# A change to a kernel

A Trainium2 kernel in Tile. Each change is traced through the code before it is run; then its result is given, and at the end why.

## The inputs

From the reference program:

~~~python
D_MODEL = 1024
BATCH = 1
SEQ = 2048
DEPTH = 2
DENSE_HEAD_DIM = 128
N_FOX_HEADS = 4
N_SB_HEADS = 4
FOX_W = N_FOX_HEADS * DENSE_HEAD_DIM
SB_W = N_SB_HEADS * DENSE_HEAD_DIM
EVEN_WIDTH = FOX_W + SB_W
EVEN_SIZES = (FOX_W, FOX_W, FOX_W, N_FOX_HEADS, SB_W, SB_W, SB_W, EVEN_WIDTH)
EVEN_IN = sum(EVEN_SIZES)
DIL_HEAD_DIM = 64
DILATED_PAIRS = ((128, 1), (512, 4), (2048, 16))
N_DIL_GROUPS = len(DILATED_PAIRS)
N_DIL_HEADS = 8
DIL_W = N_DIL_GROUPS * N_DIL_HEADS * DIL_HEAD_DIM
ODD_WIDTH = N_DIL_HEADS * DIL_HEAD_DIM
ODD_SIZES = (DIL_W, DIL_W, DIL_W, ODD_WIDTH)
ODD_IN = sum(ODD_SIZES)
Q_BLOCK = 128
RMS_EPS = 1e-6
N_EVEN = (DEPTH + 1) // 2
N_ODD = DEPTH // 2
kernel_name = "hybrid_fox_stickbreak_dilated_gated"
_drawn_inputs = setup_inputs
def setup_inputs(seed: int = 0) -> dict:
    key = jax.random.key(seed)
    ks = jax.random.split(key, 13)
    f32 = jnp.float32
    x = jax.random.normal(ks[0], (BATCH, SEQ, D_MODEL), f32)
    even_norm = 1.0 + 0.02 * jax.random.normal(ks[1], (N_EVEN, D_MODEL), f32)
    even_w_in = jax.random.normal(ks[2], (N_EVEN, D_MODEL, EVEN_IN), f32) * D_MODEL ** -0.5
    even_b_f = (jnp.linspace(1.0, 4.0, N_FOX_HEADS, dtype=f32)[None, :]
                + 0.1 * jax.random.normal(ks[3], (N_EVEN, N_FOX_HEADS), f32))
    even_q_gain = 1.0 + 0.02 * jax.random.normal(ks[4], (N_EVEN, DENSE_HEAD_DIM), f32)
    even_k_gain = 1.0 + 0.02 * jax.random.normal(ks[5], (N_EVEN, DENSE_HEAD_DIM), f32)
    even_w_out = jax.random.normal(ks[6], (N_EVEN, EVEN_WIDTH, D_MODEL), f32) * EVEN_WIDTH ** -0.5
    odd_norm = 1.0 + 0.02 * jax.random.normal(ks[7], (N_ODD, D_MODEL), f32)
    odd_w_in = jax.random.normal(ks[8], (N_ODD, D_MODEL, ODD_IN), f32) * D_MODEL ** -0.5
    odd_q_gain = 1.0 + 0.02 * jax.random.normal(ks[9], (N_ODD, DIL_HEAD_DIM), f32)
    odd_k_gain = 1.0 + 0.02 * jax.random.normal(ks[10], (N_ODD, DIL_HEAD_DIM), f32)
    odd_w_out = jax.random.normal(ks[11], (N_ODD, ODD_WIDTH, D_MODEL), f32) * ODD_WIDTH ** -0.5
    return {"x": x, "even_norm": even_norm, "even_w_in": even_w_in, "even_b_f": even_b_f,
            "even_q_gain": even_q_gain, "even_k_gain": even_k_gain, "even_w_out": even_w_out,
            "odd_norm": odd_norm, "odd_w_in": odd_w_in, "odd_q_gain": odd_q_gain,
            "odd_k_gain": odd_k_gain, "odd_w_out": odd_w_out}
def setup_inputs(seed=0):
    import zlib
    import numpy as np
    out = dict(_drawn_inputs(seed))
    spreads = {}
    factors = {'even_norm': 5.184,
     'even_q_gain': 8.0,
     'even_k_gain': 8.0,
     'odd_norm': 8.0,
     'odd_q_gain': 8.0,
     'odd_k_gain': 8.0}
    for name, (base, spread) in spreads.items():
        noise = np.random.default_rng([zlib.crc32(name.encode()), seed]).standard_normal(out[name].shape)
        drawn = base * np.exp(spread * noise) if base else spread * noise
        out[name] = __import__('jax').numpy.asarray(drawn.astype(out[name].dtype))
    for name, factor in factors.items():
        out[name] = (out[name] * factor).astype(out[name].dtype)
    return out
~~~

## The kernel

This version passes the check below.

~~~python
import itertools
from contextlib import ExitStack
import concourse.bass as bass
import concourse.tile as tile
from concourse import mybir
from concourse._compat import with_exitstack
F32 = mybir.dt.float32
F32R = mybir.dt.float32r
BF = mybir.dt.bfloat16
AF = mybir.ActivationFunctionType
OP = mybir.AluOpType
AX = mybir.AxisListType
PSUM = bass.MemoryType.PSUM
DRAM = bass.MemoryType.DRAM
P = 128
S = 2048
D = 1024
KT = D // P
CH = 512
NCH = S // CH
TPC = CH // P
NTT = S // P
EPS = 1e-6
NEG = -1e30
GROUPS = ((128, 1), (512, 4), (2048, 16))
HEADS = 8
HD = 64
HG = 4
HW = HG * HD
UW = HW + 2 * HG
TABLE = "natural_log_exp_and_others"
class K:
    def __init__(self, ctx, tc):
        self.tc, self.nc = tc, tc.nc
        pool = lambda c, **a: c.enter_context(tc.tile_pool(reuse_waits="tile", **a))
        self.pool = pool
        self.consts = pool(ctx, name="consts", bufs=1)
        self.small = pool(ctx, name="small", bufs=3)
        self.bigs = pool(ctx, name="big", bufs=8)
        self.wps = pool(ctx, name="wp", bufs=4)
        self.raws = pool(ctx, name="raw", bufs=4)
        self.ws = pool(ctx, name="w", bufs=1)
        self.hs = pool(ctx, name="h", bufs=1)
        self.cs = pool(ctx, name="c", bufs=4)
        self.psum = ctx.enter_context(tc.tile_pool(name="psum", bufs=1, space=PSUM))
        self.dram = ctx.enter_context(tc.tile_pool(name="scratch", bufs=1, space=DRAM))
    def table(self):
        self.tc.keep_in_program_order(self.nc.scalar.preload_act_table_set(TABLE))
    def big(self, shape, dt=F32, name="big"):
        return self.bigs.tile(shape, dt, name=name, tag="big")
    def w4(self, shape, dt=F32, name="w4", tag="x"):
        return self.ws.tile(shape, dt, name=name, tag=tag, bufs=XB if tag == "x" else 1)
    def c2(self, shape=(P, CH), dt=F32, name="c2", tag="c"):
        return self.cs.tile(list(shape), dt, name=name, tag=tag, bufs={"c": 4, "res": 4}.get(tag, 2))
    def ps(self, tag, name="ps"):
        return self.psum.tile([P, CH], F32, name=name, tag=tag, bufs=4)
    def split(self, hi, lo, src, hi_on="act", lo_on="dve", scale=None):
        nc = self.nc
        if scale is not None:
            nc.scalar.activation(hi, src, AF.Copy, scale=scale)
            nc.vector.scalar_tensor_tensor(lo, src, scale, hi.bitcast(F32), op0=OP.mult, op1=OP.subtract)
            return
        if hi_on == "act":
            nc.scalar.activation(hi, src, AF.Copy)
        elif hi_on == "pool":
            nc.gpsimd.tensor_scalar(hi, src, 1.0, 1.0, op0=OP.mult, op1=OP.mult)
        else:
            nc.vector.tensor_copy(hi, src)
        (nc.vector if lo_on == "dve" else nc.gpsimd).tensor_tensor(lo, src, hi.bitcast(F32), op=OP.subtract)
    def mm3(self, out, a, b, start, stop):
        mm = self.nc.tensor.matmul
        mm(out, a[0], b[0], start=start, stop=False)
        mm(out, a[0], b[1], start=False, stop=False)
        mm(out, a[1], b[0], start=False, stop=stop)
    def rstd(self, ss, n, width):
        nc, sm = self.nc, self.small
        ms = sm.tile([P, n], F32, name="ms", tag=f"ms{n}")
        nc.vector.tensor_scalar(ms, ss, 1.0 / width, EPS, op0=OP.mult, op1=OP.add)
        lg = sm.tile([P, n], F32, name="lg", tag=f"lg{n}")
        nc.scalar.activation(lg, ms, AF.Ln)
        r = sm.tile([P, n], F32, name="r", tag=f"r{n}")
        nc.scalar.activation(r, lg, AF.Exp, scale=-0.5)
        t = sm.tile([P, n], F32, name="t", tag=f"t{n}")
        nc.vector.tensor_tensor(t, r, r, op=OP.mult)
        nc.vector.tensor_tensor(t, t, ms, op=OP.mult)
        nc.vector.tensor_scalar(t, t, -0.5, 1.5, op0=OP.mult, op1=OP.add)
        r2 = sm.tile([P, n], F32, name="r2", tag=f"r2{n}")
        nc.vector.tensor_tensor(r2, r, t, op=OP.mult)
        return r2
    def norms(self, cs, n, width):
        nc = self.nc
        ss = self.small.tile([P, len(cs) * n], F32, name="ss", tag=f"ss{n}")
        for g, c in enumerate(cs):
            sq = self.c2([P, n, width], name="sq")
            nc.scalar.activation(sq.rearrange("p a b -> p (a b)"), c, AF.Square)
            nc.vector.tensor_reduce(ss[:, g * n:(g + 1) * n], sq, axis=AX.X, op=OP.add)
        return self.rstd(ss, len(cs) * n, width).rearrange("p (g n) -> p g n", g=len(cs))
    def normalise(self, x):
        nc = self.nc
        ss = self.small.tile([P, 1], F32, name="ssx")
        nc.scalar.activation(self.c2([P, D], BF, name="junk"), x, AF.Square, accum_out=ss)
        nc.scalar.activation(x, x, AF.Copy, scale=self.rstd(ss, 1, D))
    def transposed(self, x, gain, dst, done=None):
        for z in range(2):
            pt = self.ps("t")
            for j in range(4):
                self.nc.tensor.transpose(pt[:, j * P:(j + 1) * P], x[:, (z * 4 + j) * P:(z * 4 + j + 1) * P], self.ident)
            d = dst(z)
            for j in range(4):
                c = z * 4 + j
                self.nc.scalar.activation(d[:, j], pt[:, j * P:(j + 1) * P], AF.Copy, scale=gain[:, c:c + 1])
            if done:
                done(z, d)
    def transpose_to(self, T, src, t, gain):
        nc = self.nc
        x = self.w4([P, D], name="xt")
        nc.sync.dma_start(x, src[t * P:(t + 1) * P, :])
        yield
        self.normalise(x)
        yield
        self.transposed(x, gain, lambda z: self.c2([P, 4, P], name="te"),
                        lambda z, d: nc.sync.dma_start(T[:, z * 4:(z + 1) * 4, t * P:(t + 1) * P], d))
A11, A12, S2, S3, S1, A22, S4 = range(7)
ROUND = S // 2
URGENT = 100
XB = 3
class Weights:
    def __init__(self, k, panels):
        self.k, self.ready = k, []
        self.loads = ((w, seg, i, q) for i, (w, seg) in enumerate(panels) for q in ("11", "21", "12", "22"))
        self.raw = {}
        self.loaded = 0
        self.gen = self.prepare(panels)
    def load(self, upto):
        nc = self.k.nc
        while self.loaded < upto:
            self.loaded += 1
            nxt = next(self.loads, None)
            if nxt is None:
                return
            w, seg, i, q = nxt
            n = sum(c[1] for c in seg[0])
            raw = self.k.raws.tile([P, 4, n], F32, name="wraw", tag="raw")
            rows = slice(0, CH) if q[0] == "1" else slice(CH, D)
            at = 0
            for c0, m in seg[int(q[1]) - 1]:
                nc.sync.dma_start(raw[:, :, at:at + m], w[rows, c0:c0 + m].rearrange("(k p) n -> p k n", p=P))
                at += m
            self.raw[i, q] = raw
    def prepare(self, panels):
        k, nc = self.k, self.k.nc
        for i, (w, seg) in enumerate(panels):
            n = sum(c[1] for c in seg[0])
            self.load(4 * i + 4)
            b11, b21, b12, b22 = [self.raw.pop((i, q)) for q in ("11", "21", "12", "22")]
            tt = lambda e, o, x, y, op, s: e.tensor_tensor(o[:, s], x[:, s], y[:, s], op=op)
            for j, (src, work) in enumerate((
                (b11, ()), (b21, ()),
                (b11, ((nc.gpsimd, b12, b22, b12, OP.subtract), (nc.gpsimd, b11, b12, b11, OP.add))),
                (b12, ()),
                (b11, ((nc.gpsimd, b21, b21, b11, OP.subtract), (nc.gpsimd, b11, b22, b11, OP.subtract))),
                (b21, ()), (b22, ()),
            )):
                for h in range(2):
                    s = slice(2 * h, 2 * h + 2)
                    for args in work:
                        tt(*args, s)
                    t = k.wps.tile([P, 2, 2, n], F32R, name="wop", tag="wp")
                    k.split(t[:, :, 0], t[:, :, 1], src[:, s], "act", "pool" if j in (1, 3, 5) else "dve")
                    self.ready.append(t)
                    yield
                if j >= 3:
                    self.load(4 * i + 2 + j)
    def ahead(self, n):
        while len(self.ready) < n and next(self.gen, "end") != "end":
            pass
    def get(self):
        self.ahead(3)
        return self.ready.pop(0)
def panel(k, A, W, mode, emit, tick, after=None, n=256):
    nc = k.nc
    ng = 4 if n > 256 else 2
    pairs = 4 // ng
    width = CH if n == 256 else n
    def product(j):
        banks = [k.ps("s" if ng == 2 or j % 2 else "t") for _ in range(ng)]
        a = A[j]
        for h in range(2):
            w = W.get()
            for g, bank in enumerate(banks):
                for p in range(1 if mode == "d" else pairs):
                    t = slice((g * pairs + p) * P, (g * pairs + p + 1) * P)
                    for i in range(2):
                        kk = 2 * h + i
                        x = [a[:, kk, z] if mode == "d" else a[:, kk, z, t] for z in range(2)]
                        y = [w[:, i, z, g * P:(g + 1) * P] if mode == "d" else w[:, i, z] for z in range(2)]
                        out = bank if mode == "d" else bank[:, p * n:(p + 1) * n]
                        k.mm3(out, *((y, x) if mode == "d" else (x, y)), p == kk == 0, kk == 3 and (mode == "d" or p == pairs - 1))
            tick()
        if after:
            after(j)
        return [bank[:, :width] for bank in banks]
    def plus(out, x, y):
        with k.tc.high_priority(URGENT):
            for g in range(ng):
                nc.vector.tensor_tensor(out[g], x[g], y[g], op=OP.add)
    def result(block, half, x, y):
        cs = []
        for g in range(ng):
            c = k.c2(name="c", tag="res")[:, :width]
            with k.tc.high_priority(URGENT):
                nc.vector.tensor_tensor(c, x[g], y[g], op=OP.add)
            cs.append(c)
        emit(block, half, cs)
    def kept(name):
        t = k.w4([P, ng, width], name=name, tag=name)
        return [t[:, g] for g in range(ng)]
    u, u3 = kept("u"), kept("u3")
    y = product(A11)
    with k.tc.high_priority(URGENT):
        for g in range(ng):
            nc.scalar.activation(u[g], y[g], AF.Copy)
    result(0, 0, u, product(A12))
    plus(u, u, product(S2))
    plus(u3, u, product(S3))
    y = product(S1)
    result(1, 1, u3, y)
    plus(u, u, y)
    result(1, 0, u3, product(A22))
    result(0, 1, u, product(S4))
def left(k, T, r, A, staged=True):
    nc = k.nc
    tt = lambda o, a, b, op, e=None: (e or nc.vector).tensor_tensor(o, a, b, op=op)
    sub, plus = OP.subtract, OP.add
    def new(name):
        t = k.big([P, 4, 2, CH], F32R, name=name)
        A.append(t)
        return t
    def put(t, kk, src):
        k.split(t[:, kk, 0], t[:, kk, 1], src, "act", "dve")
    tags = itertools.cycle(("ld", "q", "pT") if staged else ("c",))
    def piece(block, kk):
        c = k.c2(name="lp", tag=next(tags))
        t0 = r * ROUND + block * CH
        nc.sync.dma_start(c, T[:, kk, t0:t0 + CH])
        return c
    half = lambda t, kk: [t[:, kk, z].bitcast(F32) for z in range(2)]
    if staged:
        F = k.big([P, KT, CH], name="stage")
        for z in range(2):
            nc.sync.dma_start(F[:, z * 4:(z + 1) * 4], T[:, z * 4:(z + 1) * 4, r * ROUND:r * ROUND + CH])
    for z, name in enumerate(("A11", "A12")):
        t = new(name)
        for kk in range(4):
            put(t, kk, F[:, z * 4 + kk] if staged else piece(0, z * 4 + kk))
        yield
    t = new("S2")
    for kk in range(4):
        l21, s = piece(1, kk), piece(1, 4 + kk)
        tt(s, l21, s, plus, nc.gpsimd if kk % 2 else None)
        if staged:
            tt(s, s, F[:, kk], sub)
            tt(F[:, 4 + kk], F[:, 4 + kk], s, sub, nc.gpsimd)
            tt(F[:, kk], F[:, kk], l21, sub, nc.gpsimd if kk % 2 else None)
        else:
            for h in half(A[A11], kk):
                tt(s, s, h, sub)
        put(t, kk, s)
    yield
    t = new("S3")
    for kk in range(4):
        if staged:
            s = F[:, kk]
        else:
            s = piece(1, kk)
            hi, lo = half(A[A11], kk)
            tt(s, hi, s, sub)
            tt(s, s, lo, plus)
        put(t, kk, s)
    yield
    t = new("S1")
    for kk in range(4):
        l21, s = piece(1, kk), piece(1, 4 + kk)
        tt(s, l21, s, plus, nc.gpsimd if kk % 2 else None)
        put(t, kk, s)
    yield
    t = new("A22")
    for kk in range(4):
        put(t, kk, piece(1, 4 + kk))
    yield
    t = new("S4")
    for kk in range(4):
        if staged:
            s = F[:, 4 + kk]
        else:
            s = k.c2(name="lp")
            hi, lo = half(A[A12], kk)
            h2, l2 = half(A[S2], kk)
            tt(s, hi, h2, sub)
            tt(s, s, lo, plus)
            tt(s, s, l2, sub)
        put(t, kk, s)
    yield
def left_direct(k, x, A):
    nc = k.nc
    tt = lambda o, a, b, op: nc.vector.tensor_tensor(o, a, b, op=op)
    def load(t):
        xt = k.w4([P, D], name="xt", tag={2: "u", 3: "u3"}.get(t, "x"))
        for z in range(2):
            nc.sync.dma_start(xt[:, z * CH:(z + 1) * CH], x[t * P:(t + 1) * P, z * CH:(z + 1) * CH])
        xs[t] = xt
    def tile(t, F):
        if TPC <= t + 2 < 2 * TPC:
            load(t + 2)
        i = slice(t % TPC * P, (t % TPC + 1) * P)
        xt = xs.pop(t)
        k.normalise(xt)
        k.transposed(xt, k.ge, lambda z: F[:, z * 4:(z + 1) * 4, i])
        return i
    def put(j, i, src, hi_on="pool"):
        k.split(A[j][:, :, 0, i], A[j][:, :, 1, i], src, hi_on, "dve")
    xs = {}
    for t in range(TPC):
        load(t)
    yield
    fa = k.big([P, KT, CH], name="fa")
    A.extend([None] * 7)
    new = lambda *js: [A.__setitem__(j, k.big([P, 4, 2, CH], F32R, name=f"A{j}")) for j in js]
    new(A11, A12)
    for t in range(TPC):
        i = tile(t, fa)
        put(A11, i, fa[:, :4, i])
        put(A12, i, fa[:, 4:, i])
    fb = k.big([P, KT, CH], name="fb")
    new(S2)
    for t in range(TPC):
        i = tile(TPC + t, fb)
        s = k.c2([P, 4, P], name="s2")
        tt(s, fb[:, :4, i], fb[:, 4:, i], OP.add)
        tt(s, s, fa[:, :4, i], OP.subtract)
        put(S2, i, s)
        tt(fa[:, 4:, i], fa[:, 4:, i], s, OP.subtract)
    for j, src in ((S3, fa[:, :4]), (S1, fb[:, :4]), (A22, fb[:, 4:]), (S4, fa[:, 4:])):
        new(j)
        for kk in range(4):
            if j == S3:
                tt(fa[:, kk], fa[:, kk], fb[:, kk], OP.subtract)
            if j == S1:
                tt(fb[:, kk], fb[:, kk], fb[:, 4 + kk], OP.add)
            k.split(A[j][:, kk, 0], A[j][:, kk, 1], src[:, kk], "act", "dve")
def constants(k, cp, even_norm, odd_norm, even_b_f, even_q_gain, even_k_gain, odd_q_gain, odd_k_gain):
    nc, cs = k.nc, k.consts
    jp = cp.tile([P, P], F32, name="jp", tag="c")
    nc.gpsimd.iota(jp, pattern=[[1, P]], base=0, channel_multiplier=-1,
                   allow_small_or_imprecise_dtypes=True)
    k.ident = cs.tile([P, P], F32, name="ident")
    nc.vector.tensor_scalar(k.ident, jp, 0.0, None, op0=OP.is_equal)
    k.identb = cs.tile([P, P], BF, name="identb")
    nc.vector.tensor_scalar(k.identb, jp, 0.0, None, op0=OP.is_equal)
    k.after = cs.tile([P, P], BF, name="after")
    nc.vector.tensor_scalar(k.after, jp, 0.0, NEG, op0=OP.is_gt, op1=OP.mult)
    k.notbefore = cs.tile([P, P], BF, name="notbefore")
    nc.vector.tensor_scalar(k.notbefore, jp, 0.0, NEG, op0=OP.is_ge, op1=OP.mult)
    k.blocks = cs.tile([P, P], F32, name="blocks")
    nc.gpsimd.memset(k.blocks, 0.0)
    for h in range(4):
        b = slice(h * 32, (h + 1) * 32)
        nc.vector.tensor_scalar(k.blocks[b, b], jp[b, b], 0.0, None, op0=OP.is_gt)
    with nc.allow_non_contiguous_dma(reason="small vectors"):
        for name, src in (("ge", even_norm), ("go", odd_norm)):
            t = cs.tile([P, KT], F32, name=name)
            nc.sync.dma_start(t, src.rearrange("o (k p) -> p (o k)", p=P))
            setattr(k, name, t)
        for name, src in (("gq", even_q_gain), ("gk", even_k_gain)):
            t = cs.tile([P, 1], F32, name=name)
            nc.sync.dma_start(t, src.rearrange("o p -> p o"))
            setattr(k, name, t)
        k.bf = cs.tile([P, 4], F32, name="bf")
        nc.sync.dma_start(k.bf, even_b_f.to_broadcast([P, 4]))
        for name, src in (("oq", odd_q_gain), ("ok", odd_k_gain)):
            t = cs.tile([P, HD], F32, name=name)
            nc.sync.dma_start(t, src.to_broadcast([P, HD]))
            setattr(k, name, t)
    nc.vector.tensor_scalar(k.gq, k.gq, float(P) ** -0.5, None, op0=OP.mult)
    nc.vector.scalar_tensor_tensor(k.oq, k.oq, float(HD) ** -0.5, k.ok, op0=OP.mult, op1=OP.mult)
    k.dist = cs.tile([P, 2, P], F32, name="dist")
    far = cp.tile([P, P], F32, name="far", tag="c")
    for b in range(2):
        nc.vector.tensor_scalar(far, jp, 0.0, -NEG, op0=OP.is_lt if b == 0 else OP.is_gt, op1=OP.mult)
        nc.vector.tensor_scalar(k.dist[:, b], jp, -1.0, float(P) * (1 - b), op0=OP.mult, op1=OP.add)
        nc.vector.tensor_tensor(k.dist[:, b], k.dist[:, b], far, op=OP.max)
def each(emit):
    def run(block, half, cs):
        for g, c in enumerate(cs):
            emit(block, half, g, c)
    return run
class Pace:
    def __init__(self):
        self.jobs, self.count, self.every = [], 0, 1
    def add(self, *gens):
        self.jobs.extend(gens)
    def step(self):
        while self.jobs:
            if next(self.jobs[0], "end") != "end":
                return
            self.jobs.pop(0)
    def __call__(self):
        self.count += 1
        if self.count % self.every == 0:
            self.step()
    def finish(self):
        while self.jobs:
            self.step()
def staggered(gens):
    gens, flight = iter(gens), []
    while True:
        flight = [g for g in flight if next(g, "end") != "end"]
        g = next(gens, None)
        if g is not None:
            next(g)
            flight.append(g)
        elif not flight:
            return
        yield
def even_projection(k, x, w, first, first_left):
    tc, nc = k.tc, k.nc
    c2, dr = k.c2, k.dram
    k.fT = {n: dr.tile([P, 4, 2, S], F32R, name=f"f{n}T") for n in "qk"}
    k.sT = {n: dr.tile([P, 4, 2, S], F32R, name=f"s{n}T") for n in "qk"}
    k.v = {n: dr.tile([S, 2, CH], F32R, name=f"{n}v") for n in "fs"}
    k.gT = dr.tile([P, 8, S], F32, name="gT")
    k.ncum = dr.tile([4, S], F32, name="ncum")
    k.mixT = dr.tile([P, 8, S], F32, name="mixT")
    T = dr.tile([P, KT, S], F32, name="hT0")
    y = k.consts.tile([P, 4, 32], F32, name="y")
    nc.gpsimd.memset(y, 0.0)
    r = 0
    ring, turn = [None], [0]
    def spare():
        turn[0] += 1
        return ring[0][:, turn[0] % KT]
    at = lambda block, g, n: r * ROUND + block * CH + g * n
    def qk_fox(dst, gain):
        def emit(block, half, cs):
            rs = k.norms(cs, 4, P)
            for g, src in enumerate(cs):
                one(block, half, g, src, rs[:, g])
        def one(block, half, g, src, rs):
            qn = src.rearrange("p (a b) -> p a b", a=4)
            nc.vector.tensor_tensor(qn, qn, rs.unsqueeze(2).to_broadcast([P, 4, P]), op=OP.mult)
            pt = k.ps("t")
            for pr in range(2):
                for h in range(2):
                    c = (h * 2 + pr) * P
                    nc.tensor.transpose(pt[:, c:c + P], qn[:, pr * 2 + h], k.ident)
            hl = [spare(), spare()]
            k.split(hl[0], hl[1], pt, scale=gain)
            t0 = at(block, g, 256)
            for z in range(2):
                nc.sync.dma_start(dst[:, half * 2:half * 2 + 2, z, t0:t0 + 256].bitcast(F32),
                                  hl[z].rearrange("p (h t) -> p h t", h=2).bitcast(F32))
        return emit
    def value(dst, logits=False):
        def emit(block, half, g, src):
            m = 1 if logits else 2
            t0 = at(block, g, m * P)
            hl = [spare()[:, :m * 256].rearrange("p (r c) -> p r c", r=m) for _ in range(2)]
            s = src[:, :m * 256].rearrange("p (r c) -> p r c", r=m)
            k.split(hl[0], hl[1], s)
            for z in range(2):
                nc.sync.dma_start(
                    dst[t0:t0 + m * P, z, half * 256:(half + 1) * 256].rearrange("(r p) c -> p r c", p=P).bitcast(F32),
                    hl[z].bitcast(F32))
            if logits:
                h = slice(half * 2, half * 2 + 2)
                nc.vector.tensor_tensor(y[:, h, t0 // P], src[:, 256:258], k.bf[:, h], op=OP.add)
        return each(emit)
    def qk_sb(dst):
        def emit(block, half, g, src):
            hl = [spare(), spare()]
            k.split(hl[0], hl[1], src)
            t0 = at(block, 0, 0)
            for z in range(2):
                nc.sync.dma_start(dst[:, half * 2 + g, z, t0:t0 + CH].bitcast(F32), hl[z].bitcast(F32))
        return each(emit)
    def gate(g0):
        def emit(block, half, g, src):
            e = c2(name="g")
            nc.scalar.activation(e, src, AF.Silu)
            t0 = at(block, 0, 0)
            nc.sync.dma_start(k.gT[:, g0 + half * 2 + g, t0:t0 + CH], e)
        return each(emit)
    def forget():
        a = c2([P, 4, 32], name="ya")
        v = slice(0, NTT)
        nc.gpsimd.memset(a, 0.0)
        nc.scalar.activation(a[:, :, v], y[:, :, v], AF.Abs)
        nc.scalar.activation(a[:, :, v], a[:, :, v], AF.Exp, scale=-1.0)
        nc.scalar.activation(a[:, :, v], a[:, :, v], AF.Ln, bias=1.0)
        nc.vector.tensor_scalar(y[:, :, v], y[:, :, v], -1.0, 0.0, op0=OP.mult, op1=OP.max)
        nc.vector.tensor_tensor(a[:, :, v], a[:, :, v], y[:, :, v], op=OP.add)
        pt = k.ps("t")
        nc.tensor.transpose(pt[:, :P], a.rearrange("p h t -> p (h t)"), k.ident)
        cum = c2([P, P], name="cum")
        nc.vector.tensor_copy(cum, pt[:, :P])
        nc.vector.tensor_tensor_scan(cum, cum, cum, 0.0, OP.add, OP.bypass)
        po = k.ps("t")
        nc.tensor.matmul(po[:, :1], k.blocks, cum[:, P - 1:P], start=True, stop=True)
        off = k.small.tile([P, 1], F32, name="off")
        nc.vector.tensor_copy(off, po[:, :1])
        nc.vector.tensor_scalar(cum, cum, off, None, op0=OP.add)
        for h in range(4):
            nc.sync.dma_start(k.ncum[h].rearrange("(t p) -> t p", p=P), cum[h * 32:h * 32 + NTT])
    plain = lambda c0: [[(c0, 256)], [(c0 + 256, 256)]]
    kinds = [
        ("sq", plain(1540), "d", qk_sb(k.sT["q"])),
        ("sk", plain(2052), "d", qk_sb(k.sT["k"])),
        ("sv", plain(2564), "t", value(k.v["s"])),
        ("fv", [[(1024, 256), (1536, 2)], [(1280, 256), (1538, 2)]], "t", value(k.v["f"], True)),
        ("fk", plain(512), "t", qk_fox(k.fT["k"], k.gk)),
        ("fq", plain(0), "t", qk_fox(k.fT["q"], k.gq)),
        ("g0", plain(3076), "d", gate(0)),
        ("g1", plain(3588), "d", gate(4)),
    ]
    W = Weights(k, [(w, seg) for _ in range(2) for _, seg, _, _ in kinds])
    W.ahead(1)
    for _ in first:
        pass
    A = first_left
    tick = Pace()
    tick.every = 2
    for r in range(2):
        B = []
        nxt = left(k, T, 1, B)
        ring[0] = k.big([P, KT, CH], F32R, name="ring")
        for name, seg, mode, emit in kinds:
            if r == 0 and name == "sk":
                tick.add(staggered(k.transpose_to(T, x, t, k.ge) for t in range(TPC * 2, NTT)))
            last = r == 0 and name == "g1"
            panel(k, A, W, mode, emit, tick, (lambda j: next(nxt)) if last else None,
                  258 if name == "fv" else 256)
            if r == 1 and name == "fv":
                forget()
        A = B
def merged(*gens):
    live = [[g, n, 0] for g, n in gens]
    while live:
        live.sort(key=lambda e: (e[2] + 0.5) / e[1])
        e = live[0]
        if next(e[0], "end") == "end":
            live.remove(e)
        e[2] += 1
def even_attention(k, tail):
    tc, nc = k.tc, k.nc
    c2 = k.c2
    scale = float(P) ** -0.5
    heads, bias = {}, {}
    def load_head(kind, h):
        T, V = (k.fT, k.v["f"]) if kind == "f" else (k.sT, k.v["s"])
        kt = k.big([P, 4, 2, CH], F32R, name="kt")
        vt = k.big([P, 4, 2, TPC, P], F32R, name="vt")
        def chunk(c):
            s = slice(c * CH, (c + 1) * CH)
            nc.sync.dma_start(kt[:, c].bitcast(F32), T["k"][:, h, :, s].bitcast(F32))
            for z in range(2):
                nc.sync.dma_start(vt[:, c, z].bitcast(F32),
                                  V[s, z, h * P:(h + 1) * P].rearrange("(j p) d -> p j d", p=P).bitcast(F32))
        heads[kind, h] = kt, vt
        return chunk
    def load_q(kind, h, u):
        T = k.fT if kind == "f" else k.sT
        if kind == "f" and u % 2 == 0:
            c = u // 2
            bias[h, c] = c2(name="bias")
            nc.sync.dma_start(bias[h, c], k.ncum[h:h + 1, c * CH:(c + 1) * CH].to_broadcast([P, CH]))
        q = c2([P, 2, 2 * P], F32R, name="qT", tag="q")
        nc.sync.dma_start(q.bitcast(F32), T["q"][:, h, :, u * 2 * P:(u + 1) * 2 * P].bitcast(F32))
        return q
    def qk(kind, h, u, q, tile):
        kt, vt = heads[kind, h]
        c = u // 2
        for i in range(2):
            rows = tile[:, i]
            a = [q[:, z, i * P:(i + 1) * P] for z in range(2)]
            nk = (u * 2 + i + 1) * P
            carry = None
            for kc in range(c, -1, -1):
                n = CH if kc < c else nk - c * CH
                ps = k.ps("s")
                k.mm3(ps[:, :n], a, [kt[:, kc, z, :n] for z in range(2)], True, kc < c)
                if kc == c:
                    nc.tensor.matmul(ps[:, n - P:n], k.identb, k.after if kind == "f" else k.notbefore,
                                     start=False, stop=True)
                dst = rows[:, kc * CH:kc * CH + n]
                if kind == "f":
                    m = k.small.tile([P, 1], F32, name="m")
                    nc.vector.tensor_tensor_reduce(
                        out=dst, in0=ps[:, :n], in1=bias[h, kc][:, :n], op0=OP.add, op1=OP.max,
                        scale=1.0, scalar=3.0 * NEG if carry is None else carry, accum_out=m)
                    carry = m
                else:
                    o = c2(name="omb", tag="res")
                    nc.scalar.activation(o[:, :n], ps[:, :n], AF.Sigmoid, scale=-scale)
                    nc.scalar.activation(dst, ps[:, :n], AF.Sigmoid, scale=scale)
                    oo = o[:, :n]
                    nc.vector.tensor_tensor_scan(oo[:, ::-1], oo[:, ::-1], oo[:, ::-1],
                                                 1.0 if carry is None else carry, OP.mult, OP.bypass)
                    nc.gpsimd.tensor_tensor(dst[:, :n - 1], dst[:, :n - 1], o[:, 1:n], op=OP.mult)
                    if carry is not None:
                        nc.vector.tensor_tensor(dst[:, n - 1:n], dst[:, n - 1:n], carry, op=OP.mult)
                    carry = o[:, 0:1]
                yield
            if kind == "f":
                nm = k.small.tile([P, 1], F32, name="nm")
                nc.vector.tensor_scalar(nm, carry, -1.0, None, op0=OP.mult)
                den = k.small.tile([P, 2], F32, name="den")
                cuts = [(b, min(b + 2 * CH, nk)) for b in range(0, nk, 2 * CH)]
                for z, (b, e) in enumerate(cuts):
                    nc.scalar.activation(rows[:, b:e], rows[:, b:e], AF.Exp, bias=nm,
                                         accum_out=den[:, z:z + 1])
                if len(cuts) == 2:
                    nc.vector.tensor_tensor(den[:, :1], den[:, :1], den[:, 1:], op=OP.add)
                rd = k.small.tile([P, 1], F32, name="rd")
                nc.vector.reciprocal(rd, den[:, :1])
                for b, e in cuts:
                    nc.gpsimd.tensor_scalar(rows[:, b:e], rows[:, b:e], rd, 1.0, op0=OP.mult, op1=OP.mult)
    def pv(kind, h, u, rows):
        vt = heads[kind, h][1]
        po = k.ps("s")
        gt = c2([P, 2 * P], name="gate", tag="pT")
        m = (0 if kind == "f" else 4) + h
        cols = slice(u * 2 * P, (u + 1) * 2 * P)
        nc.sync.dma_start(gt, k.gT[:, m, cols])
        def transposed(jj):
            pt = k.ps("t")
            hl = k.wps.tile([P, 2, 2, 2 * P], F32R, name="pT", tag="wp")
            for jx in range(2):
                for i in range(jx if jj == u else 0, 2):
                    nc.tensor.transpose(pt[:, (jx * 2 + i) * P:(jx * 2 + i + 1) * P],
                                        rows[:, i, (jj * 2 + jx) * P:(jj * 2 + jx + 1) * P], k.ident)
            flat = [hl[:, z].rearrange("p j t -> p (j t)") for z in range(2)]
            for s in (slice(0, 2 * P), slice(3 * P, 4 * P)) if jj == u else (slice(0, 4 * P),):
                k.split(flat[0][:, s], flat[1][:, s], pt[:, s])
            return hl
        ready = transposed(0)
        for jj in range(u + 1):
            yield
            hl = ready
            if jj < u:
                ready = transposed(jj + 1)
            for jx in range(2):
                j = jj * 2 + jx
                i0 = P if jj == u and jx else 0
                a = [vt[:, j // TPC, z, j % TPC] for z in range(2)]
                k.mm3(po[:, i0:2 * P], a, [hl[:, z, jx, i0:] for z in range(2)], j == 0, j == 2 * u + 1)
        nc.vector.tensor_tensor(gt, po[:, :2 * P], gt, op=OP.mult)
        nc.sync.dma_start(k.mixT[:, m, cols], gt)
    k.table()
    k.bias = k.dram.tile([3, 2, P, HG, 2, P], F32, name="biases")
    def slopes(g, hf):
        t = k.w4([P, HG, 2, P], name="slopes")
        for h in range(HG):
            slope = 2.0 ** (-8.0 * (g * HEADS + hf * HG + h + 1) / (3 * HEADS))
            nc.gpsimd.tensor_scalar(t[:, h], k.dist, -slope32(slope) * GROUPS[g][1], 1.0, op0=OP.mult, op1=OP.mult)
        nc.sync.dma_start(k.bias[g, hf], t)
    NU = NTT // 2
    units = [(kind, h, u) for kind in "fs" for h in range(4) for u in range(NU)]
    order = [(kind, h) for kind in "fs" for h in range(4)]
    chunk = load_head(*order[0])
    chunk(0)
    q = load_q(*units[0])
    for c in range(1, NCH):
        chunk(c)
    past = []
    for n, (kind, h, u) in enumerate(units):
        rows = k.big([P, 2, S], name="rows")
        gens = [(qk(kind, h, u, q, rows), 2 * (u // 2 + 1))]
        if n + 1 < len(units):
            q = load_q(*units[n + 1])
        nxt = order.index((kind, h)) + 1
        if u == 1 and nxt <= 6:
            slopes((nxt - 1) // 2, (nxt - 1) % 2)
        if nxt < len(order) and u >= 3:
            if u == 3:
                chunk = load_head(*order[nxt])
            else:
                chunk(u - 4)
        if len(past) == 2:
            v = past.pop(0)
            gens.append((pv(*v[0], v[1]), v[0][2] + 1))
        merged(*gens)
        past.append(((kind, h, u), rows))
    tail()
    for v in past:
        merged((pv(*v[0], v[1]), 1))
def odd_layer(k, x, x1, even_w_out, w_in, w_out, out):
    tc, nc = k.tc, k.nc
    c2, dr = k.c2, k.dram
    T = dr.tile([P, KT, S], F32, name="hT1")
    plain = lambda c0: [[(c0, 256)], [(c0 + 256, 256)]]
    outs = [(even_w_out, plain(n * CH)) for n in range(2)]
    rounds = [[(n, g) for g in gs for n in "qkv"] + [("gate", 0)] for gs in ((1, 0, 2), (2, 1, 0))]
    cols = lambda n, g: plain(3 * 1536 if n == "gate" else "qkv".index(n) * 1536 + g * 512)
    W = Weights(k, outs * 2 + [(w_in, cols(*j)) for js in rounds for j in js])
    A = []
    yield W, (left(k, k.mixT, 0, A))
    tick = Pace()
    def residual(r, n):
        def emit(block, half, g, src):
            t0 = r * ROUND + block * CH + g * 256
            c0 = n * CH + half * 256
            view = lambda d: d[t0:t0 + 256, c0:c0 + 256].rearrange("(r p) c -> p r c", p=P)
            a = c2([P, 2, 256], name="x1t")
            nc.sync.dma_start(a, view(x))
            nc.vector.tensor_tensor(a, src.rearrange("p (r c) -> p r c", r=2), a, op=OP.add)
            nc.sync.dma_start(view(x1), a)
        return each(emit)
    for r in range(2):
        B = []
        nxt = left(k, k.mixT, 1, B) if r == 0 else left(k, T, 0, B)
        for n in range(2):
            panel(k, A, W, "t", residual(r, n), tick, (lambda j: next(nxt)) if n == 1 else None)
            if r == 1 and n == 0:
                tick.finish()
        A = B
        tick.add(staggered([k.transpose_to(T, x1, t, k.go) for t in range(r * 8, r * 8 + 8)]))
    qk = [dr.tile([S, 2, 2, HW], F32, name=f"qk{g}") for g in range(3)]
    vv = [dr.tile([S, 2, HW], F32, name=f"vv{g}") for g in range(3)]
    uu = dr.tile([S, 3, 2, UW], F32, name="uu")
    gg = dr.tile([S, 2, HW], F32, name="gg")
    def emitter(r, name, grp):
        def emit(block, half, cs):
            n = 2 * HG
            if name in "qk":
                rs = k.norms(cs, n, HD)
            for g, c in enumerate(cs):
                t0 = r * ROUND + block * CH + g * 256
                rows = lambda d: d[t0:t0 + 256].rearrange("(r p) c -> p r c", p=P)
                if name == "v":
                    dst = vv[grp][:, half]
                elif name == "gate":
                    e = c2(name="e")
                    nc.vector.tensor_scalar(e, c, -80.0, None, op0=OP.max)
                    nc.scalar.activation(e, e, AF.Exp, scale=-1.0)
                    nc.scalar.activation(e, e, AF.Ln, bias=1.0)
                    nc.scalar.activation(e, e, AF.Exp, scale=-1.0)
                    nc.vector.tensor_tensor(c, c, e, op=OP.mult)
                    dst = gg[:, half]
                else:
                    v = c.rearrange("p (a b) -> p a b", a=n)
                    nc.vector.tensor_tensor(v, v, rs[:, g].unsqueeze(2).to_broadcast([P, n, HD]), op=OP.mult)
                    if name == "q":
                        nc.gpsimd.tensor_tensor(v, v, k.oq.unsqueeze(1).to_broadcast([P, n, HD]), op=OP.mult)
                    dst = qk[grp][:, half, "qk".index(name)]
                nc.sync.dma_start(rows(dst), c.rearrange("p (r c) -> p r c", r=2))
        return emit
    box = k.big([P, 4, HG, 2, P], F32R, name="box")
    bias = box[:, 0].bitcast(F32)
    values = [box[:, 3].bitcast(F32).rearrange("p a b c -> p (a b c)")[:, i * HW:(i + 1) * HW] for i in range(4)]
    values += [k.hs.tile([P, HW], F32, name=f"v{i}") for i in range(2)]
    ring = box[:, 1:3].rearrange("p x a b c -> p (x a b c)").rearrange("p (z h s t) -> p z h s t", z=2, h=2, s=4)
    turn = [0]
    def attention(g, hf, rs, ns):
        dil = GROUPS[g][1]
        fresh = []
        def slopes():
            nc.sync.dma_start(bias, k.bias[g, hf])
            fresh.append(g)
        qkv = qk[g][:, hf].rearrange("(m d) z c -> d m z c", d=dil)
        vvv = vv[g][:, hf].rearrange("(m d) c -> d m c", d=dil)
        uuv = uu.rearrange("(m d) g f c -> d m g f c", d=dil)
        def load(r, n):
            ld = c2([P, 2, HW], name="ld", tag="ld")
            nc.sync.dma_start(ld, qkv[r, n * P:(n + 1) * P])
            turn[0] += 1
            v = values[turn[0] % 6]
            nc.sync.dma_start(v, vvv[r, n * P:(n + 1) * P])
            return ld, turn[0]
        def transposed(ld, zs):
            pt = k.ps("t")
            for z in zs:
                for hp in range(2):
                    nc.tensor.transpose(pt[:, (z * 2 + hp) * P:(z * 2 + hp + 1) * P],
                                        ld[:, z, hp * P:(hp + 1) * P], k.ident)
            return pt
        def keys(s, pt):
            k.split(ring[:, 0, :, s], ring[:, 1, :, s], pt[:, 2 * P:].rearrange("p (a b) -> p a b", a=2))
        def unit(r, n):
            if n and n == ns[0]:
                ld, at = load(r, n - 1)
                keys(at % 4, transposed(ld, (1,)))
            ld, at = load(r, n)
            nk = 1 if n == 0 else 2
            s = at % 4
            blocks = slice(s, s + 1) if n == 0 else slice(0, 4, 3) if s == 0 else slice(s - 1, s + 1)
            vs = [values[(at - b) % 6] for b in range(nk)]
            if s:
                vs.reverse()
            yield
            pt = transposed(ld, (0, 1))
            q = c2([P, 2, 2, P], F32R, name="q", tag="q")
            k.split(q[:, 0].rearrange("p a b -> p (a b)"), q[:, 1].rearrange("p a b -> p (a b)"), pt[:, :2 * P])
            keys(s, pt)
            yield
            if not fresh:
                slopes()
            row = k.w4([P, 2, 2, 2, P], name="row")
            ot = k.hs.tile([P, UW], F32, name="ot", tag="ot", bufs=4)
            nm = k.small.tile([P, HG], F32, name="nm4")
            sp = [k.ps("t" if busy[0] else "s").rearrange("p (h a b) -> p h a b", h=2, a=2) for _ in range(2)]
            for hp in range(2):
                for i, (za, zb) in enumerate(((0, 0), (0, 1), (1, 0))):
                    for e in range(2):
                        pr = slice(e * HD, (e + 1) * HD)
                        nc.tensor.matmul(sp[e][:, hp, :nk], q[pr, za, hp], ring[pr, zb, hp, blocks],
                                         start=i == 0, stop=i == 2)
            for hp in range(2):
                for e in range(2):
                    h = hp * 2 + e
                    b = bias[:, h, 1:] if n == 0 else bias[:, h] if s else bias[:, h, ::-1]
                    nc.vector.tensor_tensor_reduce(
                        out=row[:, hp, e, :nk], in0=sp[e][:, hp, :nk], in1=b,
                        op0=OP.add, op1=OP.max, scale=1.0, scalar=100.0 * NEG,
                        accum_out=ot[:, HW + h:HW + h + 1])
            nc.vector.tensor_scalar(nm, ot[:, HW:HW + HG], -1.0, None, op0=OP.mult)
            for h in range(HG):
                nc.scalar.activation(row[:, h // 2, h % 2, :nk], row[:, h // 2, h % 2, :nk], AF.Exp,
                                     bias=nm[:, h:h + 1], accum_out=ot[:, HW + HG + h:HW + HG + h + 1])
            yield
            pTs = []
            for hp in range(2):
                pp = k.ps("t")
                for e in range(2):
                    for b in range(nk):
                        nc.tensor.transpose(pp[:, (e * nk + b) * P:(e * nk + b + 1) * P], row[:, hp, e, b], k.ident)
                pT = c2([P, 2, nk, P], name="pT", tag="pT")
                nc.scalar.activation(pT.rearrange("p a b c -> p (a b c)"), pp[:, :2 * nk * P], AF.Copy)
                pTs.append(pT)
            yield
            po = k.ps("t")
            for hp, pT in enumerate(pTs):
                for b in range(nk):
                    for e in range(2):
                        h = hp * 2 + e
                        nc.tensor.matmul(po[e * HD:(e + 1) * HD, hp * P:(hp + 1) * P],
                                         vs[b][:, h * HD:(h + 1) * HD], pT[:, e, b],
                                         start=b == 0, stop=b == nk - 1)
            uT = k.hs.tile([P, 2, P], F32, name="uT", tag="uT", bufs=1)
            nc.scalar.activation(uT.rearrange("p a b -> p (a b)"), po[:, :2 * P], AF.Copy)
            yield
            pu = k.ps("t")
            for hp in range(2):
                nc.tensor.transpose(pu[:, hp * P:(hp + 1) * P], uT[:, hp], k.ident)
            nc.scalar.activation(ot[:, :HW], pu[:, :HW], AF.Copy)
            nc.sync.dma_start(uuv[r, n * P:(n + 1) * P, g, hf], ot)
            done[0] += 1
        for r in rs:
            for n in ns:
                yield unit(r, n)
    running, queue, busy, done = {}, [], [True], [0]
    def step():
        stages = dict(running)
        running.clear()
        for at in (1, 2, 3, 4, 3):
            if at in stages and next(stages[at], "end") != "end":
                running[at + 1] = stages[at]
        while queue:
            u = next(queue[0], None)
            if u is None:
                queue.pop(0)
                continue
            next(u)
            running[1] = u
            return
    for r in range(2):
        B = []
        nxt = left(k, T, 1, B, False)
        for i, (name, grp) in enumerate(rounds[r]):
            rate = 3.5 if r == 0 or i < 3 else 1.1
            count = [0.0]
            def beat():
                tick()
                count[0] += 1
                if count[0] >= rate:
                    count[0] -= rate
                    step()
            last = r == 0 and name == "gate"
            panel(k, A, W, "t", emitter(r, name, grp), beat, (lambda j: next(nxt)) if last else None)
            if r == 0 and i == 2:
                tick.finish()
            if name == "v":
                nblk = S // GROUPS[grp][1] // P
                if nblk == 1:
                    if r == 1:
                        queue.extend(attention(grp, hf, range(16), range(1)) for hf in range(2))
                else:
                    ns = range(r * nblk // 2, (r + 1) * nblk // 2)
                    queue.extend(attention(grp, hf, range(GROUPS[grp][1]), ns) for hf in range(2))
        A = B
    busy[0] = False
    ws = []
    for n in range(2):
        t = k.big([P, 4, 2, CH], F32R, name="wof")
        for kk in range(0, 4, 2):
            raw = k.raws.tile([P, 2, CH], F32, name="wraw", tag="raw")
            nc.sync.dma_start(raw, w_out[kk * P:(kk + 2) * P, n * CH:(n + 1) * CH].rearrange("(k p) n -> p k n", p=P))
            k.split(t[:, kk:kk + 2, 0], t[:, kk:kk + 2, 1], raw, "pool", "dve")
        ws.append(t)
    def final(t):
        rows = slice(t * P, (t + 1) * P)
        whole = k.big([P, 4096], name="fin")
        u = whole[:, :6 * UW].rearrange("p (g f c) -> p g f c", g=3, f=2)
        gt = whole[:, 1600:1600 + 512]
        xx = whole[:, 2112:2112 + D]
        nc.sync.dma_start(u, uu[rows])
        nc.sync.dma_start(gt, gg[rows].rearrange("p f c -> p (f c)"))
        nc.sync.dma_start(xx, x1[rows, :])
        yield
        sm = k.small
        m, den = u[:, :, :, HW:HW + HG], u[:, :, :, HW + HG:]
        top = sm.tile([P, 2, HG], F32, name="top")
        nc.vector.tensor_tensor(top, m[:, 0], m[:, 1], op=OP.max)
        nc.vector.tensor_tensor(top, top, m[:, 2], op=OP.max)
        wt = sm.tile([P, 3, 2, HG], F32, name="wt3")
        nc.vector.tensor_tensor(wt, m, top.unsqueeze(1).to_broadcast([P, 3, 2, HG]), op=OP.subtract)
        nc.scalar.activation(wt, wt, AF.Exp)
        de = sm.tile([P, 3, 2, HG], F32, name="de")
        nc.vector.tensor_tensor(de, wt, den, op=OP.mult)
        sd = sm.tile([P, 2, HG], F32, name="sd")
        nc.vector.tensor_tensor(sd, de[:, 0], de[:, 1], op=OP.add)
        nc.vector.tensor_tensor(sd, sd, de[:, 2], op=OP.add)
        nc.vector.reciprocal(sd, sd)
        nc.vector.tensor_tensor(wt, wt, sd.unsqueeze(1).to_broadcast([P, 3, 2, HG]), op=OP.mult)
        for g in range(3):
            v = u[:, g, :, :HW].rearrange("p f (h d) -> p f h d", h=HG)
            nc.vector.tensor_tensor(v, v, wt[:, g].unsqueeze(3).to_broadcast([P, 2, HG, HD]), op=OP.mult)
        mg = [u[:, g, :, :HW] for g in range(3)]
        nc.gpsimd.tensor_tensor(mg[0], mg[0], mg[1], op=OP.add)
        nc.gpsimd.tensor_tensor(mg[0], mg[0], mg[2], op=OP.add)
        nc.vector.tensor_tensor(mg[0], mg[0], gt.rearrange("p (f c) -> p f c", f=2), op=OP.mult)
        yield
        pt = k.ps("t")
        for kk in range(4):
            nc.tensor.transpose(pt[:, kk * P:(kk + 1) * P], mg[0][:, kk // 2, kk % 2 * P:(kk % 2 + 1) * P], k.ident)
        hl = [c2(dt=F32R, name="mhl") for _ in range(2)]
        k.split(hl[0], hl[1], pt)
        yield
        for n in range(2):
            acc = k.ps("s")
            col = slice(n * CH, (n + 1) * CH)
            for kk in range(4):
                k.mm3(acc, [hl[z][:, kk * P:(kk + 1) * P] for z in range(2)],
                      [ws[n][:, kk, z] for z in range(2)], kk == 0, kk == 3)
            nc.vector.tensor_tensor(xx[:, col], acc, xx[:, col], op=OP.add)
        nc.sync.dma_start(out[rows, :], xx)
    rest, flight = list(range(NTT)), []
    def finals():
        flight[:] = [f for f in flight if next(f, "end") != "end"]
        t = rest[0] if rest else None
        if t is not None and done[0] >= (64 if t < NTT // 2 else 88 + t - NTT // 2 + 1):
            flight.append(final(rest.pop(0)))
            next(flight[-1])
    while queue or running or rest or flight:
        step()
        finals()
def slope32(v):
    import numpy as np
    return float(np.float32(v))
@with_exitstack
def tile_hybrid_trunk(ctx, tc, x, even_norm, even_w_in, even_b_f, even_q_gain, even_k_gain, even_w_out,
                      odd_norm, odd_w_in, odd_q_gain, odd_k_gain, odd_w_out, out):
    k = K(ctx, tc)
    k.table()
    x1 = k.dram.tile([S, D], F32, name="x1d")
    A = []
    first = left_direct(k, x[0], A)
    next(first)
    constants(k, k.cs, even_norm, odd_norm, even_b_f, even_q_gain, even_k_gain, odd_q_gain, odd_k_gain)
    even_projection(k, x[0], even_w_in[0], first, A)
    odd = odd_layer(k, x[0], x1, even_w_out[0], odd_w_in[0], odd_w_out[0], out[0])
    W, first = next(odd)
    def tail():
        W.ahead(1)
        next(first)
    even_attention(k, tail)
    for _ in first:
        pass
    k.table()
    next(odd, None)
_INS = ["x", "even_norm", "even_w_in", "even_b_f", "even_q_gain", "even_k_gain", "even_w_out",
        "odd_norm", "odd_w_in", "odd_q_gain", "odd_k_gain", "odd_w_out"]
_OUTS = [((1, S, D), "float32")]
def kernel(**inputs):
    import numpy as _np
    import concourse.bacc as _bacc
    import concourse.tile as _tile
    from concourse import mybir as _mybir
    from concourse.bass_utils import run_bass_kernel_spmd as _run
    nc = _bacc.Bacc("TRN2", target_bir_lowering=False, num_devices=1, dynamic_dma_scratch_size=512)
    arrays, args = {}, []
    for name in _INS:
        a = _np.ascontiguousarray(inputs[name])
        arrays[f"in_{name}_dram"] = a
        args.append(nc.dram_tensor(f"in_{name}_dram", a.shape, _mybir.dt.from_np(a.dtype), kind="ExternalInput").ap())
    for i, (shape, dtype) in enumerate(_OUTS):
        dt = _mybir.dt.from_np(_np.dtype(dtype))
        args.append(nc.dram_tensor(f"out_{i}_dram", shape, dt, kind="ExternalOutput").ap())
    with _tile.TileContext(nc, schedule_with_timeline_sim=True) as tc:
        tile_hybrid_trunk(tc, *args)
    r = _run(nc, [arrays], core_ids=[0])
    return r.results[0]["out_0_dram"]
~~~

## The check

Each version is built for the chip and then run in the instruction-level simulator with its race detector on. The run must end, and the outputs must be finite and agree with the reference within bounds. A version can fail by a data race, a semaphore race, a deadlock, NaN or inf, wrong values, a read of memory that it has not written, or a refusal by the build. The simulator fills memory that was never written with NaN and refuses most reads of bytes that still belong to an earlier tile. Tile gives a tile its slot at its first write; tiles of one tag take their slots in the order in which the code first writes them, while other ready work may be reordered; a deadlock over slots is found when the kernel is built.

## Change 1, to the kernel above

~~~diff
--- before.py
+++ after.py
@@ -418,7 +418,7 @@
         g = next(gens, None)
         if g is not None:
             next(g)
-            flight.append(g)
+            flight.insert(0, g)
         elif not flight:
             return
         yield
@@ -723,7 +723,7 @@
             if r == 1 and n == 0:
                 tick.finish()
         A = B
-        tick.add(staggered([k.transpose_to(T, x1, t, k.go) for t in range(r * 8, r * 8 + 8)]))
+        tick.add(staggered(k.transpose_to(T, x1, r * 8 + t, k.go) for t in (4, 5, 6, 7, 0, 1, 2, 3)))
     qk = [dr.tile([S, 2, 2, HW], F32, name=f"qk{g}") for g in range(3)]
     vv = [dr.tile([S, 2, HW], F32, name=f"vv{g}") for g in range(3)]
     uu = dr.tile([S, 3, 2, UW], F32, name="uu")
~~~

### Trace

1. The diff, hunk by hunk.
 - `staggered`: a new generator goes to the front of `flight`, so the newest tile advances before the older one. This touches tag "x" (`XB = 3`), tag "c", the `small` tags and PSUM tag "t", for both users of `staggered`.
 - `odd_layer`: the list of `transpose_to` generators becomes a generator expression. The tile index is now `r * 8 + t` with t in 4, 5, 6, 7, 0, 1, 2, 3. This touches reads of `x1` and writes of `hT1`.

2. Does the new order in `flight` upset the slots?
 - Trip 1: tile a loads.
 - Trip 2: a runs `self.normalise(x)`, and b loads.
 - Trip 3: b normalises, a runs `transposed` and ends, and c loads.
 - A middle trip has one tile normalising, one transposing and one loading, so three "x" tiles fill three slots. The oldest has all its reads emitted before the next load.
 - At the end, `next(gens, None)` returns None while `flight` drains, then the generator returns.
 - "junk" is now written before the older tile's "te". Each takes one of four "c" slots, and neither waits for a later instruction of the other generator. The order in `flight` closes as harmless.

3. The even layer's use is `k.transpose_to(T, x, t, k.ge) for t in range(TPC * 2, NTT)`. It was already lazy, but it names only `T`, `x`, `t` and `k`, none of which is rebound. Eight tiles need about ten steps. `tick.every = 2` over 14 ticks a panel gives 7 steps in "sk" and 7 in "sv", so the job ends before "fv" with its four-bank products. This closes too.

4. When is `r` read in the second hunk? Python evaluates only the outermost iterable, the tuple, when the expression is made. `r * 8 + t` runs at each `next(gens, None)` inside `staggered`. The body of `staggered` itself starts only at the first `Pace.step`. `r` is the local variable of `odd_layer`, shared through a closure.
 - The first `tick.add` comes at the end of the r = 0 trip, and no tick follows it in that trip. The first tick is in `panel(k, A, W, "t", residual(r, n), tick, ...)` with r = 1, n = 0.
 - By then `r` is 1, so the first index is 1 * 8 + 4 = 12, not 4.
 - The whole job yields tiles 12, 13, 14, 15, 8, 9, 10, 11.

5. Are rows 1536 to 1663 of `x1` written when tile 12 loads? `residual` writes `x1` rows `t0:t0 + 256` with `t0 = r * ROUND + block * CH + g * 256`.
 - The r = 0 trip wrote rows 0 to 1023 only.
 - In the r = 1, n = 0 panel the first `tick()` comes halfway through product A11. The first `result(0, 0, ...)` is called only after A12, and it covers rows 1024 to 1535.
 - Block 1 is first emitted after S1. So `nc.sync.dma_start(x, src[t * P:(t + 1) * P, :])` for tile 12 is emitted before any write of those rows.
 - A dependency on a write traced later cannot order this read after it; the later write can only wait for the read.

6. Could slow pacing save the job? No: `if r == 1 and n == 0: tick.finish()` drains it before n = 1. Columns 512 to 1023 of rows 1024 to 2047 are written only by n = 1 (`c0 = n * CH + half * 256`). So all eight loads take unwritten columns, on any schedule. `x1` is a DRAM tile made once with `k.dram.tile([S, D], ...)`, and nothing else fills it.

7. What of `hT1`? In the r = 1, n = 1 panel, `nxt = left(k, T, 0, B)` runs. Its staged load reads `T[:, z * 4:(z + 1) * 4, 0:512]`, and its pieces read 512 to 1023. The first job wrote only columns 1024 to 2047. The second job is added after r = 1 but consumed when `for r in range(2)` has set `r` back to 0. It then transposes tiles 0 to 7, after `left` has already read their places. This is a second read of memory never written.

8. What would the bytes do downstream? The unwritten `x1` is NaN in the simulator. If the load were let through, `self.normalise(x)` would square it with `accum_out=ss`, so the row's rstd would be NaN, and `hT1` columns 1024 to 2047 would become NaN. The unwritten half of `hT1` feeds the A operands of the first odd round. NaN is therefore a consequence of the reads in steps 5 and 7.

9. Is there a race or a deadlock ahead of this? The later `x1` writes follow the reads as tracked write-after-read pairs, and step 2 closed the slots. All shapes, dtypes and allocated bytes are unchanged, and indices stay within 0 to 15, so nothing goes out of bounds.

10. Weighing. The late-bound `r` swaps the two halves. The first fault met is the load of `x1` tile 12 before any write, certain on every schedule, followed by `left` reading `hT1` columns 0 to 1023. NaN on the way is the other name that the same fault could be reported under. The forecast is a failure by a read of memory that was never written.

Verdict before the run: it reads memory that it has not written, or goes out of bounds (chance of passing: 2 in 100).

### Result

The version produced NaN or inf.

~~~text
NonfiniteError: x1d_85 has 131072 nan elements, 100%
~~~

## Trying a fix

Steps 4 and 5 found it: `r` is read late, so the first load is `x1` tile 12. The message's `x1d_85` is that DRAM tile `x1d`; 131072 is 128 rows by 1024 columns, one load, 100% unwritten. The repair must fix `r` at `tick.add`, which also mends step 7.

~~~diff
--- before.py
+++ after.py
@@ -724,5 +724,5 @@
                 tick.finish()
         A = B
-        tick.add(staggered(k.transpose_to(T, x1, r * 8 + t, k.go) for t in (4, 5, 6, 7, 0, 1, 2, 3)))
+        tick.add(staggered(k.transpose_to(T, x1, t, k.go) for t in [r * 8 + i for i in (4, 5, 6, 7, 0, 1, 2, 3)]))
     qk = [dr.tile([S, 2, 2, HW], F32, name=f"qk{g}") for g in range(3)]
     vv = [dr.tile([S, 2, HW], F32, name=f"vv{g}") for g in range(3)]
~~~

The list is the outermost iterable, so it is computed at `tick.add`: first tiles 4 to 7 and 0 to 3, then 12 to 15 and 8 to 11. Their `x1` rows are written before, and each `tick.finish()` precedes the `left` that reads them. The remaining risk is the kept `flight.insert(0, g)`: the emission order of "x", "c", `small` and PSUM "t" tiles changes, yet at most three "x" tiles are live, so a slot deadlock is unlikely. Chance of passing: 94 in 100.

The patched version passed the check.

The run confirms that, with `r` read at `tick.add`, every read finds written memory and the outputs stay within bounds; the patched version was not run on a chip. The patch cures the fault. Only the small index list is built at once; the generators stay lazy, the new tile order and `flight.insert(0, g)` stay, and no wait is added. Neither of these two kept parts was tested alone. The code shows no other place to mend.

## Why change 1 failed

The rule is Python's late binding, seen in the code: a generator expression evaluates only its outermost iterable at creation and reads other names when an element is asked for. The original kernel protected these lines by reading `r` only in `range(r * 8, r * 8 + 8)`, the outermost iterable, within the trip.

A chip would be harmed: the load precedes the residual writes it needs, so it would take whatever DRAM holds. Not run on a chip.

The trace in hindsight. Step 4 decided it, by asking when `r` is read, and step 5 tied the index to unwritten rows. Recounted: eight staggered tiles take 10 steps and a panel gives 14 ticks, so the first job ends inside r = 1, n = 0. Block 1 is first emitted after S1, at tick 10, when all eight loads are out. Steps 8 and 10 foresaw that the fault could surface as NaN, which is how it was reported. Step 7's second fault, `left` reading `hT1` columns 0 to 1023 before their writes, was not reached by the failing run; the patched version lacks it, since its first job writes those columns. The reversed `flight` order, closed in step 2, is also in the patched version, which passed.

To carry over. When a list of generators becomes a generator expression handed to a deferred job, find which names its element expression reads that are rebound later, such as an enclosing loop variable, and what value each holds whenever an element is asked for. Then check that the rows this selects are already written.
